# A change to a kernel

A Trainium2 kernel in raw Bass. Each change is traced through the code before it is run; then its result is given, and at the end why.

## The inputs

From the reference program:

~~~python
D_MODEL = 1024
BATCH = 1
SEQ = 512
DEPTH = 1
EPS = 1e-6
D_FF = 2816
MLA_HEADS = 8
QK_NOPE = 64
QK_ROPE = 32
V_DIM = 64
Q_LORA = 384
KV_LORA = 256
ROPE_THETA = 10000.0
DIL_PATTERNS = ((128, 1), (512, 4), (2048, 16))
DIL_GROUPS = len(DIL_PATTERNS)
DIL_HEADS_PER_GROUP = 8
DIL_HEADS = DIL_GROUPS * DIL_HEADS_PER_GROUP
DIL_HEAD_DIM = 64
MAX_DIL = max(r for _, r in DIL_PATTERNS)
NUM_BUCKETS = 32
MAX_DISTANCE = 2048
BLK = 128
MLA_WIDTH = MLA_HEADS * V_DIM
DIL_WIDTH = DIL_HEADS_PER_GROUP * DIL_HEAD_DIM
IN_SIZES = (Q_LORA, KV_LORA, QK_ROPE,
            DIL_HEADS * DIL_HEAD_DIM, DIL_HEADS * DIL_HEAD_DIM, DIL_HEADS * DIL_HEAD_DIM,
            D_MODEL, D_MODEL)
D_IN = int(sum(IN_SIZES))
IN_OFFSETS = tuple(int(v) for v in np.cumsum(IN_SIZES)[:-1])
NEG_INF = -1e30
kernel_name = "hybrid_mla_dilated_gated_macaron"
_drawn_inputs = setup_inputs
def setup_inputs(seed: int = 0) -> dict:
    key = jax.random.key(seed)
    ks = jax.random.split(key, 24)
    def w(k, shape, fan_in):
        return jax.random.normal(k, shape, jnp.float32) * (fan_in ** -0.5)
    def gain(k, shape):
        return 1.0 + 0.02 * jax.random.normal(k, shape, jnp.float32)
    x = jax.random.normal(ks[0], (BATCH, SEQ, D_MODEL), jnp.float32)
    offset = jax.random.randint(ks[1], (BATCH, 1), 0, 4096, dtype=jnp.int32)
    positions = offset + jnp.arange(SEQ, dtype=jnp.int32)[None, :]
    L = DEPTH
    return {
        "x": x,
        "positions": positions,
        "rel_bias": 0.5 * jax.random.normal(ks[2], (NUM_BUCKETS, DIL_HEADS), jnp.float32),
        "norm_final": gain(ks[3], (D_MODEL,)),
        "ffn1_norm": gain(ks[4], (L, D_MODEL)),
        "ffn1_w_gate": w(ks[5], (L, D_MODEL, D_FF), D_MODEL),
        "ffn1_w_up": w(ks[6], (L, D_MODEL, D_FF), D_MODEL),
        "ffn1_w_down": w(ks[7], (L, D_FF, D_MODEL), D_FF),
        "mix_norm": gain(ks[8], (L, D_MODEL)),
        "w_in": w(ks[9], (L, D_MODEL, D_IN), D_MODEL),
        "b_gate": 0.01 * jax.random.normal(ks[10], (L, 2 * D_MODEL), jnp.float32),
        "q_norm": gain(ks[11], (L, Q_LORA)),
        "w_uq": w(ks[12], (L, Q_LORA, MLA_HEADS * (QK_NOPE + QK_ROPE)), Q_LORA),
        "kv_norm": gain(ks[13], (L, KV_LORA)),
        "w_ukv": w(ks[14], (L, KV_LORA, MLA_HEADS * (QK_NOPE + V_DIM)), KV_LORA),
        "w_br_mla": w(ks[15], (L, MLA_WIDTH, D_MODEL), MLA_WIDTH),
        "w_br_dil": w(ks[16], (L, DIL_WIDTH, D_MODEL), DIL_WIDTH),
        "w_out": w(ks[17], (L, D_MODEL, D_MODEL), D_MODEL),
        "ffn2_norm": gain(ks[18], (L, D_MODEL)),
        "ffn2_w_gate": w(ks[19], (L, D_MODEL, D_FF), D_MODEL),
        "ffn2_w_up": w(ks[20], (L, D_MODEL, D_FF), D_MODEL),
        "ffn2_w_down": w(ks[21], (L, D_FF, D_MODEL), D_FF),
    }
def setup_inputs(seed=0):
    import zlib
    import numpy as np
    out = dict(_drawn_inputs(seed))
    spreads = {}
    factors = {'norm_final': 8.997,
     'ffn1_norm': 6.653,
     'mix_norm': 8.0,
     'b_gate': 64.0,
     'q_norm': 8.0,
     'kv_norm': 8.0,
     'ffn2_norm': 20.25}
    for name, (base, spread) in spreads.items():
        noise = np.random.default_rng([zlib.crc32(name.encode()), seed]).standard_normal(out[name].shape)
        drawn = base * np.exp(spread * noise) if base else spread * noise
        out[name] = __import__('jax').numpy.asarray(drawn.astype(out[name].dtype))
    for name, factor in factors.items():
        out[name] = (out[name] * factor).astype(out[name].dtype)
    return out
~~~

## The kernel

This version passes the check below. Parts that the changes do not touch are left out, as marked.

~~~python
import math
from contextlib import ExitStack
import concourse.bass as bass
import numpy as np
from concourse import mybir
F32 = mybir.dt.float32
F32R = mybir.dt.float32r
I32 = mybir.dt.int32
ALU = mybir.AluOpType
ACT = mybir.ActivationFunctionType
AX = mybir.AxisListType
P = 128
SEQ = 512
BLOCKS = SEQ // P
# ... lines 15 to 19 left out
MLA_HEADS, QK_NOPE, QK_ROPE, V_DIM = 8, 64, 32, 64
# ... lines 21 to 24 left out
GROUPS, GROUP_HEADS, HEAD_DIM = 3, 8, 64
PAIRS = GROUP_HEADS // 2
DIL_QKV = GROUPS * GROUP_HEADS * HEAD_DIM
# ... lines 28 to 52 left out
UP_BANKS = 4
# ... lines 54 to 56 left out
PIECES = {}
CHUNKS = {}
def _lay_out_stream():
    n = c = 0
    for name, pieces, chunks in (
        ("up1", 2 * KF, 2 * KF), ("down1", 3 * KM, KM), ("latent", 6, 6), ("mla", 2 * MLA_HEADS, 3 * MLA_HEADS),
        ("dil", 12 * PAIRS, 11 * PAIRS), ("merge", KM, 2 * KM), ("out", KM, KM),
        ("up2", 2 * KF, 2 * KF), ("down2", 3 * KM, KM),
    ):
        PIECES[name], CHUNKS[name] = n, c
        n, c = n + pieces, c + chunks
    PIECES["end"], CHUNKS["end"] = n, c
_lay_out_stream()
def first_chunk(h):
    return CHUNKS["mla"] + 3 * h
def gate_chunk(h):
    return CHUNKS["mla"] + 3 * h + 5
LATENTS = (KQ, KQ + 1, 0, 1, 2, None)
C_IDENT, C_ONES, C_EXPAND, C_FOLD = 0, P, 2 * P, 2 * P + SEQ
C_MOD = C_FOLD + SEQ
C_DIV = C_MOD + BLOCKS
C_CAUSAL = C_DIV + BLOCKS
C_FREQ = C_CAUSAL + P
C_TURN, C_PHASE, C_SIGN, C_EPS = C_FREQ + 1, C_FREQ + 2, C_FREQ + 3, C_FREQ + 4
C_END = C_FREQ + 5
G_FFN1, G_MIX, G_FFN2, G_FINAL, G_Q, G_KV = 0, KM, 2 * KM, 3 * KM, 4 * KM, 4 * KM + KQ
G_BIAS = G_KV + KKV
G_END = G_BIAS + 2 * KM
# ... lines 85 to 90 stand in the diff
    scaled = np.log(d / np.float32(exact)) / np.float32(math.log(MAX_DISTANCE / exact))
    large = exact + (scaled * np.float32(NUM_BUCKETS - exact)).astype(np.int32)
    return np.where(distance < exact, distance, np.minimum(large, NUM_BUCKETS - 1))
def shape_constants():
    c = np.zeros((P, C_END), np.float32)
    p = np.arange(P)
    j = np.arange(SEQ)
    c[:, C_IDENT:C_IDENT + P] = np.eye(P)
    c[:, C_ONES:C_ONES + P] = 1.0
    c[:, C_EXPAND:C_EXPAND + SEQ] = p[:, None] == j[None, :] // 4
    c[:, C_MOD:C_MOD + BLOCKS] = p[:, None] % 4 == np.arange(4)
    c[:, C_FOLD:C_FOLD + SEQ] = p[:, None] == (4 * (j % P) + j // P)[None, :] % P
    c[:, C_DIV:C_DIV + BLOCKS] = p[:, None] // 32 == np.arange(4)
    c[:, C_CAUSAL:C_CAUSAL + P] = np.where(p[None, :] <= p[:, None], 0.0, NEG_INF)
    freq = 1.0 / ROPE_THETA ** (np.arange(0, QK_ROPE, 2, dtype=np.float32) / np.float32(QK_ROPE))
    for row in range(QK_NOPE, P):
        c[row, C_FREQ] = freq.astype(np.float32)[row % 16]
        cosine = row < QK_DIM
        c[row, C_TURN] = 0.25 if cosine else 0.0
        c[row, C_PHASE] = math.pi / 2 if cosine else 0.0
        c[row, C_SIGN] = -1.0 if QK_DIM <= row < QK_DIM + 16 else 1.0
    c[:, C_EPS] = EPS
    onehot = np.zeros((NUM_BUCKETS, T5_END), np.float32)
    mask = np.full((GROUP_HEADS, T5_END), NEG_INF, np.float32)
    for g, stride in enumerate(STRIDES):
# ... lines 116 to 119 left out
        at = T5_AT[g] + np.arange(T5_LEN[g])
# ... lines 121 to 123 left out
def decoder_layer(nc, x_t, positions, rel_bias, gains_in, tables, onehot_in, mask_in, ffn, w_latent, w_lora_up,
                  w_mla_gates, w_dil, w_branches, w_out, skew, y_t):
# ... lines 126 to 136 left out
    def sem(name):
        return ctx.enter_context(nc.semaphore(name))
    with ctx:
# ... lines 140 to 157 left out
        stats = sb("stats", [P, 2, GROUPS, 2, 2 * BLOCKS])
        exchanged = work[:, 3, 0:6 * 4 * 2 * BLOCKS]
        weight = sb("weight", [P, GROUPS, 4 * BLOCKS])
# ... lines 161 to 169 left out
        t5_onehot = shared("t5_onehot", [NUM_BUCKETS, T5_END])
        t5_mask = shared("t5_mask", [GROUP_HEADS, T5_END])
        t5_row = shared("t5_row", [GROUP_HEADS, T5_END])
        t5_rel = shared("t5_rel", [NUM_BUCKETS, GROUPS * GROUP_HEADS])
        give_back(7)
        mixed = shared("mixed", [P, 2 * PAIRS, SEQ])
# ... lines 176 to 191 left out
        give_back(14)
        bias0 = shared("bias0", [P, GROUP_HEADS, 2 * P])
        bias12 = shared("bias12", [P, 2, GROUP_HEADS, P])
        dil_q = shared("dil_q", [P, GROUPS, SEQ])
        dil_k = shared("dil_k", [P, GROUPS, SEQ])
        dil_vt = shared("dil_vt", [P, 2, SEQ])
        dil_v = shared("dil_v", [P, GROUPS, BLOCKS, P])
        dil_p = shared("dil_p", [P, 2, 15 * P])
        give_back(7)
        merged_hi = shared("merged_hi", [P, KM, SEQ], F32R)
        merged_lo = shared("merged_lo", [P, KM, SEQ], F32R)
        give_back(2)
        give_back(3)
        bank = [ctx.enter_context(nc.psum_tensor(f"bank{i}", [P, SEQ], F32)) for i in range(8)]
        raw_loaded = [sem(f"raw_loaded{i}") for i in range(RAW)]
        hi_ready, lo_ready = sem("hi_ready"), sem("lo_ready")
        piece_done = sem("piece_done")
        inner_done, chunk_taken = sem("inner_done"), sem("chunk_taken")
        x_loaded = [sem(f"x_loaded{k}") for k in range(KM)]
        gains_loaded, scalars_loaded = sem("gains_loaded"), sem("scalars_loaded")
        zeros_ready, position_loaded = sem("zeros_ready"), sem("position_loaded")
        const_loaded, table_loaded = sem("const_loaded"), sem("table_loaded")
        act_rounded, act_split = sem("act_rounded"), sem("act_split")
        squared, sumsq_added = sem("squared"), sem("sumsq_added")
        norm_full, root_ready, rstd_ready = sem("norm_full"), sem("root_ready"), sem("rstd_ready")
# ... lines 217 to 223 stand in the diff
        mla_scores, mla_max, mla_exp, mla_scaled = sem("mla_scores"), sem("mla_max"), sem("mla_exp"), sem("mla_scaled")
        turned, turned_taken, pv_done = sem("turned"), sem("turned_taken"), sem("pv_done")
        mixed_taken = sem("mixed_taken")
        dil_scores, dil_taken = sem("dil_scores"), sem("dil_taken")
        dil_max, dil_exp, dil_scaled = sem("dil_max"), sem("dil_exp"), sem("dil_scaled")
        v_turned, v_taken = sem("v_turned"), sem("v_taken")
        stats_moved, weight_ready, weight_exp = sem("stats_moved"), sem("weight_ready"), sem("weight_exp")
        mixed_rounded, mixed_split = sem("mixed_rounded"), sem("mixed_split")
        merge_ready, merged_rounded, merged_split = sem("merge_ready"), sem("merged_rounded"), sem("merged_split")
        y_ready, stored = sem("y_ready"), sem("stored")
        def load(sp, s, d, source, tiles):
            if s >= RAW:
                sp.wait_ge(lo_ready, s + d - (RAW - 1))
            sp.dma_start(raw[:, s % RAW, 0:tiles * P], source).then_inc(raw_loaded[s % RAW], 16)
        def split_hi(act, s, d, tiles):
            act.wait_ge(raw_loaded[s % RAW], 16 * (s // RAW + 1) + 16 // RAW * d)
            if s >= SPLIT:
                act.wait_ge(piece_done, s + d - (SPLIT - 1))
            nc.scalar.activation(w_hi[:, s % SPLIT, 0:tiles * P], raw[:, s % RAW, 0:tiles * P],
                                 ACT.Copy).then_inc(hi_ready, 1)
        def split_lo(dve, s, d, tiles):
            dve.wait_ge(hi_ready, s + d + 1)
            nc.vector.tensor_tensor(w_lo[:, s % SPLIT, 0:tiles * P], raw[:, s % RAW, 0:tiles * P],
                                    w_hi[:, s % SPLIT, 0:tiles * P].bitcast(F32),
                                    ALU.subtract).then_inc(lo_ready, 1)
        def multiply(s, tiles, out, hi, lo, start=True, stop=True, before=None):
            last = None
            for k, t in enumerate(tiles):
# ... lines 252 to 255 left out
                first, end = start and k == 0, stop and k == len(tiles) - 1
                nc.tensor.matmul(out, a, hi(k), start=first, stop=False)
# ... lines 258 to 264 left out
        def _(sp):
            def load_up_turn(f, turn, i):
                for q in range(4):
                    if f == 0 and turn == 0 and q == 0:
                        continue
                    source = ffn[f][q % 2][bass.ds(2 * (turn + i) + q // 2, 1)]
                    load(sp, PIECES[f"up{f + 1}"] + 4 * turn + q, 4 * i, source.rearrange("a p n -> p (a n)"), TILES)
            def load_down(f):
                with sp.Fori(0, KM // 4) as i:
                    for m in range(4):
                        row = ffn[f][2][bass.ds(4 * i + m, 1)].rearrange("a p n -> p (a n)")
                        for part, (a, b) in enumerate(DOWN_PARTS):
                            load(sp, PIECES[f"down{f + 1}"] + 3 * m + part, 12 * i, row[:, a * P:b * P], b - a)
# ... lines 278 to 287 left out
            for q in range(6):
                load(sp, PIECES["latent"] + q, 0, w_latent[q], TILES)
            s = PIECES["mla"]
            load(sp, s, 0, w_lora_up[0], LORA_TILES)
            load(sp, s + 1, 0, w_mla_gates[0], TILES)
            with sp.Fori(0, PAIRS - 1) as i:
                for h in range(2):
                    up, gate = (w[bass.ds(2 * i + h + 1, 1)].rearrange("a p n -> p (a n)") for w in (w_lora_up, w_mla_gates))
                    load(sp, s + 2 + 2 * h, 4 * i, up, LORA_TILES)
                    load(sp, s + 3 + 2 * h, 4 * i, gate, TILES)
            load(sp, s + 2 * MLA_HEADS - 2, 0, w_lora_up[MLA_HEADS - 1], LORA_TILES)
            load(sp, s + 2 * MLA_HEADS - 1, 0, w_mla_gates[MLA_HEADS - 1], TILES)
            with sp.Fori(0, PAIRS) as i:
                for q in range(10):
                    load(sp, PIECES["dil"] + q, 12 * i, w_dil[bass.ds(i, 1), q].rearrange("a p n -> p (a n)"), TILES)
                last_gate = w_dil[bass.ds(i, 1), 10].rearrange("a p n -> p (a n)")
                for part in range(2):
                    load(sp, PIECES["dil"] + 10 + part, 12 * i, last_gate[:, part * HALF * P:(part + 1) * HALF * P], HALF)
            for phase, source in (("merge", w_branches), ("out", w_out)):
                with sp.Fori(0, KM // 4) as i:
                    for q in range(4):
                        load(sp, PIECES[phase] + q, 4 * i, source[bass.ds(4 * i + q, 1)].rearrange("a p n -> p (a n)"), TILES)
            load_ffn(1)
            for k in range(KM):
                sp.wait_ge(y_ready, k + 1)
                sp.dma_start(y_t[k], x[:, k, :]).then_inc(stored, 16)
            sp.wait_ge(stored, 16 * KM)
        @block.gpsimd
        def _(pool):
            pool.dma_start(position_i[QK_NOPE:P, :], positions.to_broadcast([P - QK_NOPE, SEQ])).then_inc(position_loaded, 16)
            pool.dma_start(const[:, 0:C_FREQ], tables[:, 0:C_FREQ]).then_inc(const_loaded, 16)
            pool.dma_start(t5_onehot[:, :], onehot_in).then_inc(table_loaded, 16)
# ... lines 320 to 335 stand in the diff
                pe.wait_ge(const_loaded, 16)
                pe.wait_ge(sumsq_added, k)
                nc.tensor.matmul(out, ones, source, start=True, stop=True).then_inc(norm_full, 1)
            def up_turn(f, turn, i, first=False):
                for q in range(4):
                    s = PIECES[f"up{f + 1}"] + 4 * turn + q
                    c = CHUNKS[f"up{f + 1}"] + 4 * turn + q
                    if c >= UP_BANKS:
                        free_chunk(pe, c + 4 * i, UP_BANKS)
                    pe.wait_ge(lo_ready, s + 4 * i + 1)
                    def before(k):
                        if q == 0:
                            pe.wait_ge(act_split, (0, 2 * KM + KQ + KKV)[f] + k + 1)
                        if f == 0 and q == 2 and k == 4:
                            norm(KM, sumsq[:, :], bank[7][:, :])
                    multiply(s, range(TILES), bank[c % UP_BANKS][:, :], lambda k: act_hi[:, k, :],
                             lambda k: act_lo[:, k, :], before=before if first else None).then_inc(piece_done, 1)
                    if first and f and q == 0:
                        norm(3 * KM + KQ + KKV, sumsq[:, :], bank[7][:, :])
                    if first and f == 0 and q == 2:
                        pe.wait_ge(table_loaded, 48)
                        for g in range(GROUPS):
                            last = nc.tensor.matmul(bank[4 + g][0:GROUP_HEADS, 0:T5_LEN[g]],
                                                    t5_rel[:, g * GROUP_HEADS:(g + 1) * GROUP_HEADS],
                                                    t5_onehot[:, T5_AT[g]:T5_AT[g] + T5_LEN[g]], start=True, stop=True)
                        last.then_inc(setup_pe, 1)
            def down_turn(f, turn, i):
                for m in range(4):
                    c = CHUNKS[f"down{f + 1}"] + 4 * turn + m
                    free_chunk(pe, c + 4 * i)
                    for part, (a, b) in enumerate(DOWN_PARTS):
                        s = PIECES[f"down{f + 1}"] + 12 * turn + 3 * m + part
                        pe.wait_ge(lo_ready, s + 12 * i + 1)
                        pe.wait_ge(hid_split, KF * f + b)
                        multiply(s, range(b - a), bank[c % 2][:, :], lambda k: hid_hi[:, a + k, :],
                                 lambda k: hid_lo[:, a + k, :], start=part == 0, stop=part == 2).then_inc(piece_done, 1)
            def ffn_products(f):
                up_turn(f, 0, 0, first=True)
# ... lines 374 to 377 left out
            def project(s, d, c, bank_of, before=None):
                free_chunk(pe, c)
                pe.wait_ge(lo_ready, s + d + 1)
                multiply(s, range(TILES), bank_of, lambda k: act_hi[:, k, :], lambda k: act_lo[:, k, :],
                         before=before).then_inc(piece_done, 1)
# ... lines 383 to 386 left out
            for q in range(6):
# ... lines 388 to 394 left out
                pe.wait_ge(lo_ready, PIECES["latent"] + q + 1)
                multiply(PIECES["latent"] + q, range(TILES), bank[c % UP_BANKS][:, :], lambda k: act_hi[:, k, :],
                         lambda k: act_lo[:, k, :], before=before).then_inc(piece_done, 1)
# ... lines 398 to 400 left out
            def lora(s, d, h, i):
                pe.wait_ge(lo_ready, s + d + 1)
                c = first_chunk(h)
                for part, tiles in enumerate((range(KQ, LORA_TILES), range(KQ))):
                    free_chunk(pe, c + part + 6 * i)
                    base = tiles[0]
                    multiply(s, tiles, bank[(c + part) % 2][:, :], lambda k: lat_hi[:, base + k, :],
                             lambda k: lat_lo[:, base + k, :]).then_inc(piece_done if part else inner_done, 1)
# ... lines 409 to 425 left out
            def turn_probs(h, i, part):
# ... lines 427 to 430 left out
                for key in ((0,), (1,), (2, 3))[part]:
                    for b in range(key, BLOCKS):
                        row = b * (b + 1) // 2 + key
                        last = nc.tensor.transpose(bank[5 + unit % 2][:, at:at + P], mla_p[:, row * P:(row + 1) * P], ident)
                        at += P
                last.then_inc(turned, 1)
            def attend(h, i, part):
                unit = 4 * h + 1 + part
                pe.wait_ge(turned_taken, unit + 8 * i + 1)
                row = V_DIM * (h % 2)
                at = 0
                for key in ((0,), (1,), (2, 3))[part]:
                    width = SEQ - key * P
                    last = nc.tensor.matmul(bank[7][row:row + V_DIM, key * P:SEQ], mla_v[:, key, :],
                                            probs_t[:, (3 * h + part) % 2, at:at + width],
                                            start=key == 0, stop=key == 3, skip_group_check=True)
                    at += width
                last.then_inc(pv_done, 1)
            def attention(h, i, s, d):
# ... lines 450 to 455 left out
                if h < MLA_HEADS - 1:
# ... lines 457 to 459 left out
                else:
                    c = CHUNKS["dil"]
                    project(PIECES["dil"], 0, c, bank[c % 2][:, :], turn_early)
# ... lines 463 to 465 left out
            s = PIECES["mla"]
# ... lines 467 to 470 left out
            with pe.Fori(0, PAIRS - 1) as i:
                attention(0, i, s + 2, 4 * i)
                attention(1, i, s + 4, 4 * i)
            attention(MLA_HEADS - 2, 0, s + 2 * MLA_HEADS - 2, 0)
            attention(MLA_HEADS - 1, 0, None, 0)
            def tokens(g, b):
                return slice(b * P, (b + 1) * P) if g == 0 else slice(b, SEQ, BLOCKS)
            def dil_score(g, i):
                for e in range(2):
# ... lines 480 to 482 left out
                    rows = slice(HEAD_DIM * e, HEAD_DIM * (e + 1))
                    one, two = (bank[2], bank[3]) if e == 0 else (bank[4], bank[7])
                    for b in range(BLOCKS):
                        if g == 0:
                            out = (one[:, 0:P], one[:, P:3 * P], two[:, 0:2 * P], two[:, 2 * P:SEQ])[b]
                            keys = slice(max(b - 1, 0) * P, (b + 1) * P)
                        else:
                            out, keys = one[:, b * P:(b + 1) * P], tokens(g, b)
                        last = nc.tensor.matmul(out, dil_q[rows, g, tokens(g, b)], dil_k[rows, g, keys],
# ... lines 492 to 499 left out
            def turn_dil(e, part, i):
                unit = 4 * e + part
                pe.wait_ge(turned_taken, 4 * MLA_HEADS + unit + 8 * i - 1)
# ... lines 503 to 511 left out
            def attend_dil(e, part, i):
                unit = 4 * e + part
                pe.wait_ge(turned_taken, 4 * MLA_HEADS + unit + 8 * i + 1)
                rows = slice(HEAD_DIM * e, HEAD_DIM * (e + 1))
                pt = probs_t[:, unit % 2, :]
                if part < 2:
                    for n in range(2):
                        key = 2 * part + n
                        width = min(2 * P, SEQ - key * P)
                        last = nc.tensor.matmul(bank[2][rows, key * P:key * P + width], dil_v[:, 0, key, rows],
                                                pt[:, 2 * n * P:2 * n * P + width], start=key == 0, stop=False,
                                                skip_group_check=True)
                else:
                    for b in range(BLOCKS):
                        last = nc.tensor.matmul(bank[2][rows, b:SEQ:BLOCKS], dil_v[:, part - 1, b, rows],
# ... lines 527 to 529 left out
            def dilated_pair(i, first=False):
                s, d, c, e = PIECES["dil"], 12 * i, CHUNKS["dil"], 11 * i
                def dil_project(q):
                    free_chunk(pe, c + e + (q or -1))
                    pe.wait_ge(lo_ready, s + d + q + 1)
                    multiply(s + q, range(TILES), bank[(c + q) % 2][:, :], lambda k: act_hi[:, k, :],
                             lambda k: act_lo[:, k, :]).then_inc(piece_done, 1)
# ... lines 537 to 540 left out
                def last_gate(part):
                    pe.wait_ge(lo_ready, s + d + 10 + part + 1)
                    base = part * HALF
                    multiply(s + 10 + part, range(HALF), bank[4][:, :], lambda k: act_hi[:, base + k, :],
                             lambda k: act_lo[:, base + k, :], start=part == 0, stop=part == 1,
                             before=lambda k: use(base + k - 1) if k else None).then_inc(piece_done, 1)
                if not first:
# ... lines 548 to 550 left out
                pe.wait_ge(mixed_taken, PAIRS + i)
# ... lines 552 to 585 left out
            dilated_pair(0, first=True)
            with pe.Fori(1, PAIRS) as i:
                dilated_pair(i)
            with pe.Fori(0, KM // 4) as i:
                for q in range(4):
                    s, c = PIECES["merge"] + q, CHUNKS["merge"] + 2 * q
                    pe.wait_ge(lo_ready, s + 4 * i + 1)
                    for branch in range(2):
                        base = branch * PAIRS
                        free_chunk(pe, c + branch + 8 * i)
                        last = multiply(s, range(base, base + PAIRS), bank[branch][:, :], lambda k: act_hi[:, base + k, :],
                                        lambda k: act_lo[:, base + k, :],
                                        before=(lambda k: pe.wait_ge(mixed_split, base + k + 1)) if q == 0 else None)
                        last.then_inc(piece_done if branch else inner_done, 1)
            with pe.Fori(0, KM // 4) as i:
                for q in range(4):
                    s, c = PIECES["out"] + q, CHUNKS["out"] + q
                    free_chunk(pe, c + 4 * i)
                    pe.wait_ge(lo_ready, s + 4 * i + 1)
                    multiply(s, range(TILES), bank[c % 2][:, :], lambda k: merged_hi[:, k, :], lambda k: merged_lo[:, k, :],
                             before=(lambda k: pe.wait_ge(merged_split, k + 1)) if q == 0 else None).then_inc(piece_done, 1)
# ... lines 607 to 612 left out
        def _(act):
            act.dma_start(gains[:, :], gains_in).then_inc(gains_loaded, 16)
            act.dma_start(const[:, C_FREQ:C_END], tables[:, C_FREQ:C_END]).then_inc(scalars_loaded, 16)
            def round_scaled(source, gain, hi):
                act.wait_ge(gains_loaded, 16)
                nc.scalar.activation(hi, source, ACT.Copy, scale=gain).then_inc(act_rounded, 1)
            def round_chunk(k, source, gain, hi):
                if hi is not None:
                    round_scaled(source, gain, hi)
# ... lines 622 to 624 left out
                nc.scalar.activation(square[:, :], source, ACT.Square).then_inc(squared, 1)
# ... lines 626 to 635 left out
            def up_turn(f, turn, i, first=False):
                for q in range(4):
                    s = PIECES[f"up{f + 1}"] + 4 * turn + q
                    c = CHUNKS[f"up{f + 1}"] + 4 * turn + q
                    if first:
# ... lines 641 to 648 left out
                    else:
                        nc.scalar.activation(hid_hi[:, bass.ds(2 * i + j, 1), :],
                                             work[:, 3:4, :], ACT.Copy).then_inc(hid_rounded, 1)
            def down_turn(f, turn, i, gain, final):
                for m in range(4):
                    for part in range(3):
                        s = PIECES[f"down{f + 1}"] + 12 * turn + 3 * m + part
# ... lines 656 to 660 left out
                    chunk = bass.ds(4 * i + k, 1)
# ... lines 662 to 666 left out
                    else:
                        round_chunk(4 * i + k + before, x[:, chunk, :], gains[:, bass.ds(4 * i + k + gain, 1)],
# ... lines 669 to 682 left out
            up_turn(0, 0, 0, first=True)
# ... lines 684 to 690 left out
            for q in range(6):
                s = PIECES["latent"] + q
# ... lines 693 to 712 left out
            def gate_tanh(c, k):
                act.wait_ge(chunk_taken, c + 1)
                act.wait_ge(setup_act, 1)
                nc.scalar.activation(gates[:, bass.ds(k, 1), :], work[:, 0:1, :], ACT.Tanh,
                                     bias=half_bias[:, bass.ds(k, 1)], scale=0.5).then_inc(gate_ready, 1)
# ... lines 718 to 721 left out
            def exponentials(h, i):
                for b, source in enumerate((bank[2][:, 0:P], bank[3][:, 0:2 * P], bank[2][:, P:SEQ], bank[4][:, :])):
                    if b == 0:
                        act.wait_ge(mla_max, h + 2 * i + 1)
                    row = b * (b + 1) // 2
                    nc.scalar.activation(mla_p[:, row * P:(row + b + 1) * P], source, ACT.Exp,
                                         bias=mla_stats[:, 1, b:b + 1], scale=MLA_SCALE,
                                         accum_out=mla_stats[:, 2, b:b + 1]).then_inc(mla_exp, 1)
            def take_probs(h, i):
                for part, width in enumerate((4 * P, 3 * P, 3 * P)):
# ... lines 732 to 736 left out
                    nc.scalar.copy(probs_t[:, n % 2, 0:width], bank[5 + unit % 2][:, 0:width]).then_inc(turned_taken, 1)
            def attention(h, i, s, d, following):
# ... lines 739 to 742 left out
                if h < MLA_HEADS - 1:
# ... lines 744 to 746 left out
            s = PIECES["mla"]
# ... lines 748 to 750 left out
            with act.Fori(0, PAIRS - 1) as i:
                attention(0, i, s + 2, 4 * i, (LORA_TILES, TILES))
                attention(1, i, s + 4, 4 * i, (LORA_TILES, TILES))
            attention(MLA_HEADS - 2, 0, s + 2 * MLA_HEADS - 2, 0, (TILES, 0))
            attention(MLA_HEADS - 1, 0, s + 2 * MLA_HEADS - 1, 0, (TILES, 0))
            def dil_exponentials(g, i):
                for e in range(2):
                    unit = 2 * g + e
                    act.wait_ge(dil_max, unit + 6 * i + 1)
                    for b in range(BLOCKS):
                        first, blocks = ((0, 1), (1, 2), (3, 2), (5, 2))[b] if g == 0 else (3 + 4 * g + b, 1)
                        p = dil_p[:, e, first * P:(first + blocks) * P]
# ... lines 763 to 768 left out
            def take_dil_probs(unit, i):
                width = 3 * P if unit % 4 == 1 else SEQ
                act.wait_ge(turned, 4 * MLA_HEADS + unit + 8 * i + 1)
                act.wait_ge(pv_done, 3 * MLA_HEADS + unit + 8 * i - 1)
                nc.scalar.copy(probs_t[:, unit % 2, 0:width], bank[5 + unit % 2][:, 0:width]).then_inc(turned_taken, 1)
            def dilated_pair(i, first=False):
                s, d, c, e = PIECES["dil"], 12 * i, CHUNKS["dil"], 11 * i
                for q in range(10):
                    if q or not first:
                        split_hi(act, s + q + 1, d, HALF if q == 9 else TILES)
                    if q == 0 and not first:
                        gate_tanh(c + e - 1, MLA_HEADS - 1 + 2 * i)
# ... lines 781 to 788 left out
                for unit in range(8):
                    take_dil_probs(unit, i)
                    if unit == 1:
                        gate_tanh(c + e + 9, MLA_HEADS + 2 * i)
                    if unit == 4:
                        split_hi(act, s + 12, d, TILES)
            dilated_pair(0, first=True)
            with act.Fori(1, PAIRS) as i:
                dilated_pair(i)
            act.wait_ge(piece_done, PIECES["merge"])
            for k in range(2 * PAIRS):
                if k == PAIRS:
                    gate_tanh(CHUNKS["merge"] - 1, 2 * KM - 1)
                act.wait_ge(mixed_taken, k + 1)
                nc.scalar.copy(act_hi[:, k, :], mixed[:, k, :]).then_inc(mixed_rounded, 1)
            with act.Fori(0, KM // 4) as i:
                for q in range(4):
                    split_hi(act, PIECES["merge"] + q + 1, 4 * i, TILES)
                    act.wait_ge(merge_ready, q + 4 * i + 1)
                    act.wait_ge(gains_loaded, 16)
                    nc.scalar.copy(merged_hi[:, bass.ds(4 * i + q, 1), :], work[:, 2:3, :]).then_inc(merged_rounded, 1)
            for k in range(KM):
                split_hi(act, PIECES["out"] + k + 1, 0, TILES)
                act.wait_ge(chunk_taken, CHUNKS["out"] + k + 1)
                round_chunk(2 * KM + KQ + KKV + k, x[:, k, :], gains[:, G_FFN2 + k:G_FFN2 + k + 1], act_hi[:, k, :])
            up_turn(1, 0, 0, first=True)
# ... lines 815 to 820 left out
        def _(dve):
# ... lines 822 to 832 left out
            def split_scaled(k, source, gain, hi, lo):
                dve.wait_ge(act_rounded, k + 1)
                nc.vector.scalar_tensor_tensor(out=lo, in0=source, scalar=gain, in1=hi.bitcast(F32),
                                               op0=ALU.mult, op1=ALU.subtract).then_inc(act_split, 1)
            def split_chunk(k, source, gain, hi, lo, sums, first):
                if lo is not None:
                    split_scaled(k, source, gain, hi, lo)
                dve.wait_ge(squared, k + 1)
                if first:
# ... lines 842 to 854 left out
            def rotation_angles(q):
                rows = slice(QK_NOPE, P)
                a, n = rope[rows, :], turns[rows, :]
# ... lines 858 to 861 left out
                if q == 0:
                    dve.wait_ge(position_loaded, 16)
                    dve.wait_ge(scalars_loaded, 16)
                    nc.vector.tensor_copy(n, position_i[rows, :]).then_inc(own, one())
                    dve.wait_ge(own, so_far())
                    nc.vector.tensor_scalar(a, n, const[rows, C_FREQ:C_FREQ + 1], None, ALU.mult).then_inc(own, one())
                elif q == 1:
                    dve.wait_ge(own, so_far())
                    nc.vector.tensor_scalar(n, a, 1.0 / (2 * math.pi), const[rows, C_TURN:C_TURN + 1],
# ... lines 871 to 877 left out
                else:
                    dve.wait_ge(own, so_far())
                    nc.vector.tensor_scalar(a, a, const[rows, C_PHASE:C_PHASE + 1], None, ALU.add).then_inc(own, one())
                    dve.wait_ge(own, so_far())
                    nc.vector.tensor_scalar(a, a, 3.1415925, -3.1415925, ALU.min, ALU.max).then_inc(angle_ready, 1)
            def bias_rows():
                dve.wait_ge(setup_pe, 1)
                for g in range(GROUPS):
                    at = slice(T5_AT[g], T5_AT[g] + T5_LEN[g])
                    last = nc.vector.tensor_tensor(t5_row[:, at], bank[4 + g][0:GROUP_HEADS, 0:T5_LEN[g]],
                                                   t5_mask[:, at], ALU.add)
                last.then_inc(rows_ready, 1)
            def up_turn(f, turn, i, first=False, rotate=False):
                for q in range(4):
                    s = PIECES[f"up{f + 1}"] + 4 * turn + q
# ... lines 893 to 895 left out
                    if first:
# ... lines 897 to 899 left out
                    if q % 2 == 0:
                        dve.wait_ge(piece_done, s + 4 * i + 1)
                        nc.vector.tensor_tensor(work[:, 0, :], bank[c % UP_BANKS][:, :], rstd[:, :], ALU.mult).then_inc(chunk_taken, 1)
                    else:
                        dve.wait_ge(silu_ready, hidden + 2 * i + 1)
                        nc.vector.tensor_tensor(work[:, 2, :], work[:, 1, :], rstd[:, :], ALU.mult).then_inc(own, one())
                        dve.wait_ge(piece_done, s + 4 * i + 1)
                        dve.wait_ge(own, so_far())
                        nc.vector.tensor_tensor(work[:, 3, :], bank[c % UP_BANKS][:, :], work[:, 2, :], ALU.mult).then_inc(chunk_taken, 1)
                        chunk = bass.ds(2 * i + j, 1)
# ... lines 910 to 917 left out
            def down_turn(f, turn, i, gain, final):
                for m in range(4):
                    for part in range(3):
                        s = PIECES[f"down{f + 1}"] + 12 * turn + 3 * m + part
# ... lines 922 to 926 left out
                    chunk = bass.ds(4 * i + k, 1)
                    dve.wait_ge(piece_done, s + 12 * i + 1)
# ... lines 929 to 934 left out
                    if gain is not None:
                        hi, lo, g = act_hi[:, chunk, :], act_lo[:, chunk, :], gains[:, bass.ds(4 * i + k + gain, 1)]
# ... lines 937 to 941 left out
            def gate_take(p, parity, before):
                dve.wait_ge(piece_done, p)
# ... lines 944 to 961 left out
            up_turn(0, 0, 0, first=True)
# ... lines 963 to 967 left out
            dve.wait_ge(skew_stored, 16)
# ... lines 969 to 975 left out
            s, c = PIECES["latent"], CHUNKS["latent"]
            low, high = slice(QK_NOPE, QK_DIM), slice(QK_DIM, P)
            split_lo(dve, s + 1, 0, TILES)
            for q in range(5):
# ... lines 980 to 984 left out
                dve.wait_ge(piece_done, s + q + 1)
# ... lines 986 to 995 left out
            source = bank[(c + 5) % UP_BANKS]
            dve.wait_ge(piece_done, s + 6)
            dve.wait_ge(own, so_far())
            nc.vector.tensor_tensor(mla_k[low, 0, :], source[low, :], work[low, 2, :], ALU.mult).then_inc(own, one())
            nc.vector.tensor_tensor(rotated[low, :], source[high, :], work[high, 2, :], ALU.mult).then_inc(chunk_taken, 1)
# ... lines 1001 to 1011 left out
            def take_query(h, i, parity):
                low, high = slice(QK_NOPE, QK_DIM), slice(QK_DIM, P)
# ... lines 1014 to 1020 left out
            def add_rotated(h, c):
                low = slice(QK_NOPE, QK_DIM)
# ... lines 1023 to 1029 left out
            def maxima(h, i):
                dve.wait_ge(mla_scores, h + 2 * i + 1)
                for b, source in enumerate((bank[2][:, 0:P], bank[3][:, 0:2 * P], bank[2][:, P:SEQ], bank[4][:, :])):
                    last = nc.vector.tensor_reduce(mla_stats[:, 0, b:b + 1], source, AX.X, ALU.max)
# ... lines 1034 to 1036 left out
            def normalize(h, i):
# ... lines 1038 to 1040 left out
                for b in range(BLOCKS):
                    row = b * (b + 1) // 2
                    p = mla_p[:, row * P:(row + b + 1) * P]
                    nc.vector.tensor_scalar(p, p, mla_stats[:, 3, b:b + 1], None, ALU.mult).then_inc(mla_scaled, 1)
            def take_mixed(k, units, source):
                dve.wait_ge(pv_done, units)
                nc.vector.tensor_copy(mixed[:, bass.ds(k, 1), :], source.rearrange("p (a n) -> p a n", a=1)).then_inc(mixed_taken, 1)
            def take_lora(s, d, h, i, between=None):
# ... lines 1049 to 1053 left out
                dve.wait_ge(piece_done, s + d + 1)
                take_query(h, i, (c + 1) % 2)
                add_rotated(h, c + 6 * i + 2)
            def attention(h, i, s, d, following):
                maxima(h, i)
                if h < MLA_HEADS - 1:
                    take_lora(s, d, h + 1, i, lambda: normalize(h, i))
                    split_lo(dve, s + 2, d, following[0])
                    gate_take(s + d + 2, gate_chunk(h) % 2, h + 1 + 2 * i)
                    if following[1]:
                        split_lo(dve, s + 3, d, following[1])
                else:
                    normalize(h, i)
                    split_lo(dve, s + 2, d, following[0])
                if h % 2:
                    take_mixed(h // 2 + i, 3 * h + 3 + 6 * i, bank[7][:, :])
            s = PIECES["mla"]
            take_lora(s, 0, 0, 0, query_norm_and_rotary_key)
            split_lo(dve, s + 2, 0, LORA_TILES)
            gate_take(s + 2, gate_chunk(-1) % 2, None)
            split_lo(dve, s + 3, 0, TILES)
            with dve.Fori(0, PAIRS - 1) as i:
                enter_loop(i, 2 * 2)
                attention(0, i, s + 2, 4 * i, (LORA_TILES, TILES))
                attention(1, i, s + 4, 4 * i, (LORA_TILES, TILES))
            leave_loop(PAIRS - 1)
# ... lines 1080 to 1086 stand in the diff
                    head = bass.ds(2 * i + e, 1)
                    def biased(out, source, bias):
                        return nc.vector.scalar_tensor_tensor(out=out, in0=source, scalar=DIL_SCALE, in1=bias,
                                                              op0=ALU.mult, op1=ALU.add)
                    p = dil_p[:, e, :]
                    if g == 0:
                        biased(p[:, 0:P].rearrange("p (a n) -> p a n", a=1), one[:, 0:P].rearrange("p (a n) -> p a n", a=1),
                               bias0[:, head, P:2 * P])
                        biased(p[:, P:3 * P].rearrange("p (a n) -> p a n", a=1),
                               one[:, P:3 * P].rearrange("p (a n) -> p a n", a=1), bias0[:, head, :])
                        last = biased(p[:, 3 * P:7 * P].rearrange("p (a n) -> p a n", a=2),
                                      two[:, :].rearrange("p (a n) -> p a n", a=2),
                                      bias0[:, head, :].to_broadcast([P, 2, 2 * P]))
                        spans = ((0, p[:, 0:P].rearrange("p (a n) -> p a n", a=1)),
                                 (1, p[:, P:7 * P].rearrange("p (a n) -> p a n", a=3)))
                    else:
                        first = (3 + 4 * g) * P
                        view = p[:, first:first + SEQ].rearrange("p (a n) -> p a n", a=BLOCKS)
                        last = biased(view, one[:, :].rearrange("p (a n) -> p a n", a=BLOCKS),
                                      bias12[:, g - 1, head, :].to_broadcast([P, BLOCKS, P]))
                        spans = ((0, view),)
                    last.then_inc(dil_taken, 1)
                    dve.wait_ge(dil_taken, 2 * g + e + 6 * i + 1)
                    for b, view in spans:
                        last = nc.vector.tensor_reduce(stats[:, 0, g, min(g, 1), 2 * b + e:2 * (b + view.shape[1]) + e - 1:2],
                                                       view, AX.X, ALU.max, negate=True)
                    last.then_inc(dil_max, 1)
            def take_projection(out, s, d, parity):
                dve.wait_ge(piece_done, s + d + 1)
                nc.vector.tensor_tensor(out, bank[parity][:, :], rstd[:, :], ALU.mult).then_inc(chunk_taken, 1)
            def group_weights(i):
# ... lines 1118 to 1120 left out
                for at, n, mask in ((0, 8, div), (64, 16, mod)):
                    size = n * 8
                    view = "p (r k e) -> p r k e"
                    nc.vector.tensor_tensor(
                        moved[:, at:at + size].rearrange(view, k=BLOCKS, e=2),
                        bank[7][:, at:at + size].rearrange(view, k=BLOCKS, e=2),
                        mask.rearrange("p (a k e) -> p a k e", a=1, e=1).to_broadcast([P, n, BLOCKS, 2]), ALU.mult).then_inc(own, one())
                dve.wait_ge(own, so_far())
                for t in range(2):
                    for e in range(2):
                        source = moved[:, 0:64].rearrange("p (a t k e) -> p t e a k", a=BLOCKS, t=2, e=2)[:, t, e]
                        nc.vector.tensor_reduce(stats[:, t, 0, 1, e:8:2], source, AX.X, ALU.add)
                        for g in (1, 2):
                            source = moved[:, 64:192].rearrange("p (b t g k e) -> p t g e b k", b=BLOCKS, t=2, g=2, e=2)
                            last = nc.vector.tensor_reduce(stats[:, t, g, 0, e:8:2], source[:, t, g - 1, e], AX.X, ALU.add)
# ... lines 1136 to 1143 left out
                top = neg_top[:, :].rearrange("p (a n) -> p a n", a=1).to_broadcast([P, GROUPS, 4 * BLOCKS])
                nc.vector.tensor_tensor(weight[:, :, :], top, maxima_of, ALU.subtract).then_inc(weight_ready, 1)
                dve.wait_ge(weight_exp, i + 1)
                parts = exchanged[:, 0:GROUPS * 4 * BLOCKS]
                nc.vector.tensor_tensor(parts.rearrange("p (g n) -> p g n", g=GROUPS), weight[:, :, :],
                                                    sums_of, ALU.mult).then_inc(own, one())
                dve.wait_ge(own, so_far())
                nc.vector.tensor_reduce(total[:, :], parts.rearrange("p (g n) -> p n g", g=GROUPS), AX.X, ALU.add).then_inc(own, one())
# ... lines 1152 to 1154 left out
                inverse = total[:, :].rearrange("p (a n) -> p a n", a=1).to_broadcast([P, GROUPS, 4 * BLOCKS])
                nc.vector.tensor_tensor(weight[:, :, :], weight[:, :, :], inverse, ALU.mult).then_inc(own, one())
                dve.wait_ge(own, so_far())
            def scale_probs(e):
                for g, order, b, blocks, first, width in ((0, 0, 0, 1, 0, P), (0, 0, 1, 3, P, 2 * P),
                                                          (1, 1, 0, 4, 7 * P, P), (2, 1, 0, 4, 11 * P, P)):
                    view = dil_p[:, e, first:first + blocks * width].rearrange("p (b n) -> p b n", b=blocks)
                    at = 8 * order + 2 * b + e
                    by = weight[:, g, at:at + 2 * blocks - 1:2].rearrange("p (b n) -> p b n", n=1)
                    nc.vector.tensor_tensor(view, view, by.to_broadcast([P, blocks, width]), ALU.mult).then_inc(dil_scaled, 1)
            def dilated_pair(i, first=False):
                s, d, c, e = PIECES["dil"], 12 * i, CHUNKS["dil"], 11 * i
                for q in range(12):
                    tiles = HALF if q in (9, 10) else TILES
                    if q or not first:
# ... lines 1170 to 1176 left out
                    if q == 0 and not first:
                        take_mixed(PAIRS - 1 + i, 3 * MLA_HEADS + 8 * i, bank[2][:, :])
                    if q < 9:
                        take_projection(out, s + q, d, (c + q) % 2)
                    if q == 9:
                        group_weights(i)
                        scale_probs(0)
                        gate_take(s + d + 10, (c + 9) % 2, MLA_HEADS + 2 * i)
                        scale_probs(1)
                gate_take(s + d + 12, 4, MLA_HEADS + 2 * i + 1)
            dilated_pair(0, first=True)
            with dve.Fori(1, PAIRS) as i:
                enter_loop(i - 1, 2 + 1 + 2 + 4)
                dilated_pair(i)
            leave_loop(PAIRS - 1)
            for k in range(2 * PAIRS):
                if k == PAIRS:
                    take_mixed(2 * PAIRS - 1, 3 * MLA_HEADS + 8 * PAIRS, bank[2][:, :])
# ... lines 1195 to 1197 left out
            with dve.Fori(0, KM // 4) as i:
                for q in range(4):
                    s, c = PIECES["merge"] + q, CHUNKS["merge"] + 2 * q
                    m = 4 * i + q
                    split_lo(dve, s + 1, 4 * i, TILES)
                    dve.wait_ge(inner_done, MLA_HEADS + q + 4 * i + 1)
                    nc.vector.scalar_tensor_tensor(out=work[:, 0:1, :], in0=gates[:, bass.ds(m, 1), :], scalar=1.0,
                                                   in1=bank[0][:, :].rearrange("p (a n) -> p a n", a=1),
                                                   op0=ALU.add, op1=ALU.mult).then_inc(chunk_taken, 1)
                    dve.wait_ge(piece_done, s + 4 * i + 1)
                    nc.vector.scalar_tensor_tensor(out=work[:, 1:2, :], in0=gates[:, bass.ds(m + KM, 1), :], scalar=1.0,
# ... lines 1209 to 1214 left out
                    nc.vector.tensor_tensor(merged_lo[:, bass.ds(m, 1), :], work[:, 2:3, :],
                                            merged_hi[:, bass.ds(m, 1), :].bitcast(F32), ALU.subtract).then_inc(merged_split, 1)
            clear_sums()
            with dve.Fori(0, KM // 4) as i:
                for q in range(4):
                    s, c = PIECES["out"] + q, CHUNKS["out"] + q
                    chunk = bass.ds(4 * i + q, 1)
                    split_lo(dve, s + 1, 4 * i, TILES)
                    dve.wait_ge(piece_done, s + 4 * i + 1)
# ... lines 1224 to 1227 left out
                    split_chunk(4 * i + q + 2 * KM + KQ + KKV, x[:, chunk, :], gains[:, bass.ds(4 * i + q + G_FFN2, 1)],
                                act_hi[:, chunk, :], act_lo[:, chunk, :], sumsq[:, :], False)
            up_turn(1, 0, 0, first=True)
# ... lines 1231 to 1247 left out
def kernel(**inputs):
# ... lines 1249 to 1260 left out
    for name, a in zip(("tables", "onehot", "t5_masks"), shape_constants()):
        put(name, a)
    for f in ("ffn1", "ffn2"):
        for w in ("gate", "up", "down"):
            put(f"{f}_{w}", _tiles(given[f"{f}_w_{w}"][0]))
    w_in = given["w_in"][0]
    rotary = _swapped(w_in[:, IN_ROPE:IN_Q])
    put("w_latent", _tiles(np.concatenate([w_in[:, IN_KV:IN_ROPE], w_in[:, :IN_KV], rotary, rotary], axis=1)))
    gates = _tiles(w_in[:, IN_GATES:])
    put("w_mla_gates", gates[:MLA_HEADS])
    pairs = []
    for pair in range(PAIRS):
        def heads(start, g):
            at = start + (g * GROUP_HEADS + 2 * pair) * HEAD_DIM
            return _tiles(w_in[:, at:at + 2 * HEAD_DIM])
        qk = [heads(start, g) for g in range(GROUPS) for start in (IN_Q, IN_K)]
        pairs.append(np.concatenate([*qk, *(heads(IN_V, g) for g in range(GROUPS)), gates[MLA_HEADS + 2 * pair:MLA_HEADS + 2 * pair + 2]]))
    put("w_dil", np.stack(pairs))
    up_q = given["w_uq"][0].reshape(Q_LORA, MLA_HEADS, QK_DIM)
    up_kv = _tiles(given["w_ukv"][0])
    rows = []
    for h in range(MLA_HEADS):
        query = np.concatenate([up_q[:, h, :QK_NOPE], _swapped(up_q[:, h, QK_NOPE:])], axis=1)
        rows.append(np.concatenate([_tiles(query)[0], up_kv[h]], axis=1))
    put("w_lora_up", np.stack(rows))
    put("w_branches", np.concatenate([_tiles(given["w_br_mla"][0]), _tiles(given["w_br_dil"][0])], axis=2))
# ... lines 1287 to 1293 stand in the diff
                  ffn, a["w_latent"], a["w_lora_up"], a["w_mla_gates"], a["w_dil"], a["w_branches"], a["w_out"],
                  skew, y_t)
    result = run_bass_kernel_spmd(nc, [{"in_" + n: v for n, v in arrays.items()}], core_ids=[0]).results[0]["y_t"]
    return np.ascontiguousarray(result.reshape(D_MODEL, SEQ).T).reshape(1, SEQ, D_MODEL)
~~~

## The check

Each version is built for the chip and then run in the instruction-level simulator with its race detector on. The run must end, and the outputs must be finite and agree with the reference within bounds. A version can fail by a data race, a semaphore race, a deadlock, NaN or inf, wrong values, a read of memory that it has not written, or a refusal by the build. The simulator fills memory that was never written with NaN and refuses most reads of bytes that still belong to an earlier tile.

## Change 1, to the kernel above

~~~diff
--- before.py
+++ after.py
@@ -85,6 +85,7 @@
 T5_LEN = (3 * P - 1, 2 * P - 1, 2 * P - 1)
 T5_AT = (0, T5_LEN[0], T5_LEN[0] + T5_LEN[1])
 T5_END = sum(T5_LEN)
+COPIES = 16
 def t5_bucket(distance):
     exact = NUM_BUCKETS // 2
     d = np.maximum(distance, 1).astype(np.float32)
@@ -217,7 +218,8 @@
         silu_ready, hid_rounded, hid_split = sem("silu_ready"), sem("hid_rounded"), sem("hid_split")
         angle_ready, rows_ready = sem("angle_ready"), sem("rows_ready")
         setup_act, setup_pe = sem("setup_act"), sem("setup_pe")
-        skew_stored, bias_loaded = sem("skew_stored"), sem("bias_loaded")
+        skew_stored = sem("skew_stored")
+        bias_loaded = [sem(f"bias_loaded{g}") for g in range(GROUPS)]
         own = sem("own")
         gate_ready = sem("gate_ready")
         head_ready, mask_ready = sem("head_ready"), sem("mask_ready")
@@ -320,16 +322,17 @@
             pool.dma_start(t5_mask[:, :], mask_in).then_inc(table_loaded, 16)
             pool.dma_start(t5_rel[:, :], rel_bias).then_inc(table_loaded, 16)
             pool.wait_ge(rows_ready, 1)
-            copies = skew.rearrange("h (p n) -> h p n", p=P)[:, :, 0:T5_END]
-            row = t5_row[:, :].rearrange("h (a n) -> h a n", a=1).to_broadcast([GROUP_HEADS, P, T5_END])
-            pool.dma_start(copies, row).then_inc(skew_stored, 16)
+            row = t5_row[:, :].rearrange("h (a n) -> h a n", a=1).to_broadcast([GROUP_HEADS, COPIES, T5_END])
+            pool.dma_start(skew.rearrange("c h n -> h c n"), row).then_inc(skew_stored, 16)
             pool.wait_ge(skew_stored, 16)
-            pool.wait_ge(mixed_taken, PAIRS)
+            pool.wait_ge(piece_done, PIECES["mla"] + 2 * MLA_HEADS - 1)
             for g, width in enumerate((2 * P, P, P)):
-                source = bass.AP(skew.tensor, T5_AT[g] + P - 1,
-                                 [[T5_END, P], [P * (T5_END + 1), GROUP_HEADS], [1, width]])
-                table = bias0[:, :, :] if g == 0 else bias12[:, g - 1, :, :]
-                pool.dma_start(table, source).then_inc(bias_loaded, 16)
+                for first in range(0, P, COPIES):
+                    source = bass.AP(skew.tensor, T5_AT[g] + P - 1 - first,
+                                     [[GROUP_HEADS * T5_END - 1, COPIES], [T5_END, GROUP_HEADS], [1, width]])
+                    rows = slice(first, first + COPIES)
+                    table = bias0[rows, :, :] if g == 0 else bias12[rows, g - 1, :, :]
+                    pool.dma_start(table, source).then_inc(bias_loaded[g], 16)
         @block.tensor
         def _(pe):
             def norm(k, source, out):
@@ -1080,7 +1083,7 @@
             attention(MLA_HEADS - 2, 0, s + 2 * MLA_HEADS - 2, 0, (TILES, 0))
             attention(MLA_HEADS - 1, 0, s + 2 * MLA_HEADS - 1, 0, (TILES, 0))
             def dil_maxima(g, i):
-                dve.wait_ge(bias_loaded, 16 * GROUPS)
+                dve.wait_ge(bias_loaded[g], 16 * (P // COPIES))
                 for e in range(2):
                     dve.wait_ge(dil_scores, 2 * g + e + 6 * i + 1)
                     one, two = (bank[2], bank[3]) if e == 0 else (bank[4], bank[7])
@@ -1287,7 +1290,7 @@
     put("w_out", _tiles(given["w_out"][0]))
     nc = bacc.Bacc("TRN2", target_bir_lowering=False, num_devices=1)
     a = {n: nc.dram_tensor("in_" + n, v.shape, mybir.dt.from_np(v.dtype), kind="ExternalInput").ap() for n, v in arrays.items()}
-    skew = nc.dram_tensor("skew", (GROUP_HEADS, P * (T5_END + 1)), F32, kind="Internal").ap()
+    skew = nc.dram_tensor("skew", (COPIES, GROUP_HEADS, T5_END), F32, kind="Internal").ap()
     y_t = nc.dram_tensor("y_t", (KM, P, SEQ), F32, kind="ExternalOutput").ap()
     ffn = [[a[f"{f}_{w}"] for w in ("gate", "up", "down")] for f in ("ffn1", "ffn2")]
     decoder_layer(nc, a["x_t"], a["positions"], a["rel_bias"], a["gains"], a["tables"], a["onehot"], a["t5_masks"],
~~~

### Trace

1. Hunks, in order.
 - `COPIES = 16` is added.
 - `bias_loaded` becomes three semaphores, one per group.
 - On the Pool queue, the store into `skew` writes 16 copies instead of 128. The wait before the loads changes from `mixed_taken, PAIRS` to `piece_done, PIECES["mla"] + 2 * MLA_HEADS - 1`. Three loads into `bias0`/`bias12` become 24 loads of 16 partitions each.
 - `dil_maxima` waits on `bias_loaded[g]` for `16 * (P // COPIES)`.
 - The DRAM tensor `skew` becomes `(COPIES, GROUP_HEADS, T5_END)`. No PSUM bank changes.

2. Sizes. `T5_LEN` is (383, 255, 255), so `T5_END` = 893 and `T5_AT` = (0, 383, 638). `skew` holds 16 * 8 * 893 = 114304 elements. One copy is 8 * 893 = 7144 elements.

3. The store. The destination `skew.rearrange("c h n -> h c n")` has shape [8, 16, 893]. The source `row` is `t5_row` broadcast to [8, 16, 893]. The shapes agree, the last dim is contiguous on both sides, and each destination element is named once; only the source repeats, which is allowed. Every element of `skew` is written, where the old tensor left its last column unwritten. `t5_row` is ready through `pool.wait_ge(rows_ready, 1)`, which the DVE raises after the last group.

4. Does the read still give the same diagonal? Old: partition p read flat offset `T5_AT[g] + 127 + 893p + j` in a row whose copies were 894 apart, so it read column `T5_AT[g] + 127 - p + j` of copy p. New: partition first + q reads `T5_AT[g] + 127 - first + q * (7144 - 1) + 893h + j`, which is copy q, head h, column `T5_AT[g] + 127 - (first + q) + j`. With p = first + q the columns match. Trip first = 0, q = 0 gives column 127 + j; a middle trip, first = 64, q = 5, gives 58 + j; the last, first = 112, q = 15, gives 0 + j. The values are unchanged.

5. Bounds. For g = 0 the largest column is 127 + 255 = 382, inside 383. For g = 1 and 2 it is 127 + 127 = 254, inside 255. The lowest start offset is 0 + 127 - 112 = 15, not negative. The largest flat index, at g = 2, first = 0, q = 15, h = 7, is 765 + 107145 + 6251 + 127 = 114288, below 114304. No access leaves the tensor, and all bytes read were stored.

6. Destination shapes. `bias0[rows, :, :]` is [16, 8, 256] and the source counts are 16, 8, 256. `bias12[rows, g - 1, :, :]` is [16, 8, 128] against 16, 8, 128. Partitions sit in dim 0 only. Eight trips cover 0..127, so each table is filled whole. Descriptor runs stay at 1024 or 512 bytes, 128 rows per DMA, 3072 rows in all, the same as 3 * 1024 before.

7. Is the load ordered after the store? Both use the Pool queue, and the Trainium skill on DMA says that two DMAs through one engine are not ordered without a completion wait. `pool.wait_ge(skew_stored, 16)` remains between them, and one DMA raises that semaphore by 16, so only its full completion meets it.

8. Semaphore arithmetic. Each `bias_loaded[g]` receives 8 increments of 16 = 128. The wait asks 16 * (128 // 16) = 128. The skill warns that DMAs in flight sharing a semaphore can meet an intermediate count early; here the wait takes the whole total, so no subset meets it. Groups do not share a semaphore, so group 1's early completions cannot stand in for group 0's. The count is never cleared, so later pairs i = 1, 2, 3 pass the same wait.

9. Does each DVE read wait for its own table? In `dil_maxima(g, i)`, g = 0 reads `bias0`, g = 1 and 2 read `bias12[:, g - 1, ...]`. The wait stands at the top of the function, ahead of both values of e. Matched.

10. The moved start. `PIECES["mla"]` is s, with 16 pieces alternating lora and gate: s is lora 0, s + 1 a gate, and s + 14 is lora 7. `lora` increments `piece_done` on its second part only, so the count reaches s + 15 when lora of head 7 ends. On the PE, matmuls complete in program order, so at s + 15 every product reading `lat_hi` and `lat_lo` has finished.

11. What is live after that point, which `mixed_taken >= 4` used to cover? The attention of heads 6 and 7 still touches `mla_p`, `mla_v`, `mla_k`, `mla_stats` and queries: transposes, exponentials and `take_mixed(3)` all follow. If `bias0` or `bias12` lay on any of these, the DMA would race. The allocations at lines 176 to 191, and so the first tenants freed by `give_back(14)`, are left out. The printed sizes: `bias0` is 8 * 256 * 4 = 8192 bytes per partition and `bias12` is 2 * 8 * 128 * 4 = 8192, 16384 together, and they are the first allocations after the release. `lat_hi` and `lat_lo` each hold `KQ + KKV` = 3 + 2 = 5 chunks of 512 floats, 10240 bytes, 20480 together. The two tables fit inside the pair if that pair opens the region. The wait names precisely the last reader of the pair, which agrees with that layout, but no printed line proves it.

12. Other users of the latent pair. ACT writes `lat_hi` and the DVE reads it while producing `lat_lo`; by `split_scaled` that read raises `act_split`. The waits of the PE before its first lora are in omitted lines. With those kept, DVE and ACT accesses precede `piece_done` by a chain through the PE.

13. Can the new wait hang? `piece_done` is raised by the PE without need of the bias tables up to that point; the first consumer is `dil_maxima`, later. Pool issues nothing else afterwards in printed lines. No cycle forms. Two more semaphores are small against the 256 on the core, of which some are reserved.

14. Later reuse. `merged_hi` takes the bytes of the tables after the second `give_back(7)`. ACT writes it after `merge_ready`, which the DVE raises after all `dil_maxima` calls, each having waited its loads. By pair end all three groups have been waited for, so no load is left in flight.

15. Weighing: layout, indices, bounds and counts all close. The riskiest access is the earlier DMA write into `bias0`/`bias12` while attention of heads 6 and 7 still runs. It closes on `piece_done` at the last lora only if the latents lie under the tables, a hidden placement that the sizes support. The forecast is a pass, with a data race as the remaining risk.

Verdict before the run: it passes the check (chance of passing: 77 in 100).

### Result

The version passed the check. It also gave the right result on a Trainium2 chip.

## Why change 1 passed

A near version failed with a semaphore race:

~~~text
SemaphoreRace: DVE (I-5655) waits for semaphore $138 bias_loaded >= 128, which can be met by Pool (I-670) (incremented it to 16), Pool (I-671) (incremented it to 32), Pool (I-672) (incremented it to 48), Pool (I-673) (incremented it to 64), Pool (I-674) (incremented it to 80), Pool (I-675) (incremented it to 96), Pool (I-676) (incremented it to 112), Pool (I-677) (incremented it to 128) and also by Pool (I-686) (incremented it to 272), Pool (I-687) (incremented it to 288), Pool (I-688) (incremented it to 304), Pool (I-689) (incremented it to 320), Pool (I-690) (incremented it to 336), Pool (I-691) (incremented it to 352), Pool (I-692) (incremented it to 368), Pool (I-693) (incremented it to  [cut]
~~~

From that version to this one:

~~~diff
--- before.py
+++ after.py
@@ -219,5 +219,6 @@
         angle_ready, rows_ready = sem("angle_ready"), sem("rows_ready")
         setup_act, setup_pe = sem("setup_act"), sem("setup_pe")
-        skew_stored, bias_loaded = sem("skew_stored"), sem("bias_loaded")
+        skew_stored = sem("skew_stored")
+        bias_loaded = [sem(f"bias_loaded{g}") for g in range(GROUPS)]
         own = sem("own")
         gate_ready = sem("gate_ready")
@@ -332,5 +333,5 @@
                     rows = slice(first, first + COPIES)
                     table = bias0[rows, :, :] if g == 0 else bias12[rows, g - 1, :, :]
-                    pool.dma_start(table, source).then_inc(bias_loaded, 16)
+                    pool.dma_start(table, source).then_inc(bias_loaded[g], 16)
         @block.tensor
         def _(pe):
@@ -1083,5 +1084,5 @@
             attention(MLA_HEADS - 1, 0, s + 2 * MLA_HEADS - 1, 0, (TILES, 0))
             def dil_maxima(g, i):
-                dve.wait_ge(bias_loaded, 16 * (P // COPIES) * (g + 1))
+                dve.wait_ge(bias_loaded[g], 16 * (P // COPIES))
                 for e in range(2):
                     dve.wait_ge(dil_scores, 2 * g + e + 6 * i + 1)
~~~

The easiest place to break is the wait in `dil_maxima`. The change turns three table loads into 24, eight per group, all in flight from the Pool queue with no wait between them. The Trainium skill on DMA states that the writes of DMAs in flight are not ordered among themselves and that several sharing one semaphore can fill a count meant for an earlier one.

The near version kept one `bias_loaded` and waited for `16 * (P // COPIES) * (g + 1)`. For g = 0 that is 128 out of a total of 24 * 16 = 384. The message says so: the DVE wait `>= 128` can be met by Pool I-670 to I-677, which are group 0's eight loads, and also by I-686 onward, which by their count of 272 and up are group 2's. A count of 128 therefore did not prove that `bias0` had landed.

In this version `.then_inc(bias_loaded[g], 16)` gives each group its own semaphore, and `dve.wait_ge(bias_loaded[g], 16 * (P // COPIES))` asks 128, that semaphore's whole total. No proper subset of the eight increments meets it. The earlier kernel was safe in the same way: its wait for `16 * GROUPS` = 48 was the whole total of its three loads. The rule comes from the message and the skill page together.

The trace in hindsight. Step 8 decided it: 8 * 16 = 128 per semaphore, the wait takes the whole total, and group 1's completions cannot stand in for group 0's. Step 9 matched each wait to its table.

Step 6 says "128 rows per DMA, 3072 rows in all, the same as 3 * 1024 before". Each new load has 16 * 8 = 128 runs, and 24 * 128 = 3072, which holds.

Steps 10 to 12 rested on left-out allocation lines and guessed that the latents lie under the tables. The pass with the race detector settles that the moved wait on `piece_done` is enough in the simulator, and step 14's reuse as well; the chip run gave the right result.

To carry over. When one DMA is split into several on one semaphore, check that each wait asks for the whole total of increments that semaphore can have received, that every increment it leaves out is ordered after the wait or after the increments it counts, or that each group awaited separately has its own semaphore.
